# A change to a kernel

A Trainium2 kernel in Tile. Each change is traced through the code before it is run; then its result is given, and at the end why.

## The inputs

From the reference program:

~~~python
D_MODEL = 1024
BATCH = 1
SEQ = 2048
DEPTH = 1
GRID_W = 64
CTX_LEN = 256
EPS = 1e-6
HGRN_HEADS = 4
HGRN_DK = 128
HGRN_DV = 128
HGRN_W = HGRN_HEADS * HGRN_DK
HGRN_VW = HGRN_HEADS * HGRN_DV
HGRN_CHUNK = 64
SGU_HEADS = 4
SGU_HEAD_DIM = 128
SGU_W = SGU_HEADS * SGU_HEAD_DIM
SGU_CHUNK = 128
ROWS_PER_CHUNK = SGU_CHUNK // GRID_W
MIX_W = HGRN_VW + SGU_W
IN_W = 3 * HGRN_W + 2 * HGRN_VW + 2 * SGU_W
SPLIT_POINTS = (HGRN_W, 2 * HGRN_W, 3 * HGRN_W, 3 * HGRN_W + HGRN_VW,
                3 * HGRN_W + 2 * HGRN_VW, 3 * HGRN_W + 2 * HGRN_VW + SGU_W)
N_GROUPS = 4
EXPERTS_PER_GROUP = 8
N_EXPERTS = N_GROUPS * EXPERTS_PER_GROUP
TOP_K = 2
D_EXPERT = 512
MOE_BLOCK = 128
kernel_name = 'hybrid_hgrn2_sgu_hmoe_dit'
_first_inputs = setup_inputs
_narrow_inputs = setup_inputs
~~~

The reference program's inputs, by name, type and shape:

~~~text
x: float32 [1, 2048, 1024]
c: float32 [1, 1024]
ctx: float32 [1, 256, 1024]
c_ctx: float32 [1024]
norm1: float32 [1, 1024]
norm2: float32 [1, 1024]
w_mod: float32 [1, 1024, 6144]
b_mod: float32 [1, 6144]
w_in: float32 [1, 1024, 3584]
lb_logits: float32 [1, 2, 512]
hgrn_norm: float32 [1, 512]
sgu_norm: float32 [1, 512]
sgu_w: float32 [1, 4, 128, 128]
sgu_b: float32 [1, 4, 128]
w_out: float32 [1, 1024, 1024]
w_group: float32 [1, 1024, 4]
b_group: float32 [1, 4]
w_router: float32 [1, 1024, 32]
b_router: float32 [1, 32]
w_gate: float32 [1, 32, 1024, 512]
w_up: float32 [1, 32, 1024, 512]
w_down: float32 [1, 32, 512, 1024]
final_norm: float32 [1024]
~~~

## The kernel

This version passes the check below. Parts that the changes do not touch are left out, as marked.

~~~python
from contextlib import ExitStack, nullcontext
import concourse.bass as bass
import concourse.tile as tile
from concourse import mybir
from concourse.masks import make_identity
F32 = mybir.dt.float32
F32R = mybir.dt.float32r
BF16 = mybir.dt.bfloat16
I32 = mybir.dt.int32
U8 = mybir.dt.uint8
AF = mybir.ActivationFunctionType
ALU = mybir.AluOpType
AX = mybir.AxisListType
PSUM = bass.MemoryType.PSUM
DRAM = bass.MemoryType.DRAM
P = 128
D = 1024
KD = D // P
T = 2048
NT = T // P
NB = T // 512
TC = 256
W = 512
H = 4
C = 64
NG = 4
NE = 32
EPS = 1e-6
MINB, MAXB, STEP = T * 2 // P, T * 2 // P + NE - 1, 4
NJ = MAXB + 3
EXP_AND_LN = 6
LAG = 2
CQ, CZF, CZB, CI, CG, CU, CV = (512 * n for n in range(7))
class Mixer:
    def __init__(self, tc, ctx, I, dram):
        self.tc, self.nc, self.I, self.ctx = tc, tc.nc, I, ctx
        self.dram = dram
    def split(self, hi, lo, src, hi_eng="act"):
        nc = self.nc
        if hi_eng == "act":
            nc.scalar.activation(hi, src, AF.Copy)
        else:
            nc.vector.tensor_copy(hi, src)
        nc.vector.tensor_tensor(lo, src, hi.bitcast(F32), op=ALU.subtract)
    def mm3(self, ps, sh, sl, mh, ml, nk):
        nc = self.nc
        for k in range(nk):
            nc.tensor.matmul(ps, sh(k), mh(k), start=k == 0, stop=False)
            nc.tensor.matmul(ps, sh(k), ml(k), start=False, stop=False)
            nc.tensor.matmul(ps, sl(k), mh(k), start=False, stop=k == nk - 1)
    def rstd(self, out, ss, n, pool):
        nc = self.nc
        ms = pool.tile(list(out.shape), F32, tag="ms", name="ms", bufs=2)
        nc.vector.tensor_scalar(ms, ss, 1.0 / n, EPS, op0=ALU.mult, op1=ALU.add)
        nc.gpsimd.tensor_tensor(out, ms, self.nhalf[: out.shape[0]].to_broadcast(list(out.shape)), op=ALU.pow)
    def constants(self):
        nc, I = self.nc, self.I
        cp = self.cp = self.ctx.enter_context(self.tc.tile_pool(name="cp", bufs=1))
        self.ident = cp.tile([P, P], F32, name="ident")
        make_identity(nc, self.ident)
        self.nhalf = cp.tile([P, 1], F32, name="nhalf")
        nc.gpsimd.memset(self.nhalf, -0.5)
        self.epsc = cp.tile([P, 1], F32, name="epsc")
        nc.gpsimd.memset(self.epsc, EPS)
        self.ones = cp.tile([P, P], F32, name="ones")
        nc.gpsimd.memset(self.ones, 1.0)
        self.onesr = cp.tile([P, P], F32R, name="onesr")
        nc.vector.tensor_copy(self.onesr, self.ones)
        self.colT = cp.tile([P, 44], F32, name="colT")
        self.silT = cp.tile([P, KD, 2], F32, name="silT")
        self.A1 = cp.tile([P, KD, 2], F32, name="A1")
        self.B1 = cp.tile([P, KD, 2], F32, name="B1")
    def columns(self, mp):
        nc, I = self.nc, self.I
        rows = mp.tile([44, P], F32, name="rows")
        nc.sync.dma_start(rows[0:8], I["c"].rearrange("o (k p) -> (o k) p", p=P))
        nc.sync.dma_start(rows[8:16], I["c_ctx"].rearrange("(k p) -> k p", p=P))
        nc.sync.dma_start(rows[16:24], I["norm1"].rearrange("o (k p) -> (o k) p", p=P))
        nc.sync.dma_start(rows[24:28], I["hgrn_norm"].rearrange("o (k p) -> (o k) p", p=P))
        nc.sync.dma_start(rows[28:44], I["b_mod"][:, : 2 * D].rearrange("o (k p) -> (o k) p", p=P))
        ps = self.psum("t1")
        nc.tensor.transpose(ps[:, :44], rows, self.ident[:44, :44])
        nc.vector.tensor_copy(self.colT, ps[:, :44])
        nc.scalar.activation(self.silT.rearrange("p k j -> p j k"), ps[:, :16].rearrange("p (j k) -> p j k", j=2), AF.Silu)
    def modulation(self, mp, norm):
        nc, I = self.nc, self.I
        acc = [self.psum("mm") for _ in range(3)]
        last = mp.tile([P, 2, 512], F32, name="last")
        x, up = [], []
        pt = self.psum("t1")
        for k in range(KD):
# ... lines 92 to 95 left out
            w = mp.tile([P, 4, 512], F32, name="wmod", bufs=6)
# ... lines 97 to 118 left out
        row = mp.tile([2, 1536], F32, name="modrow")
# ... lines 120 to 126 left out
        m = mp.tile([P, 2 * KD, 2], F32, name="modT")
# ... lines 128 to 132 left out
    def psum(self, tag):
        t = self.pp.tile([P, 512], F32, tag=tag, name="ps_" + tag, bufs=self.pbufs[tag])
        return t
    def h_norm(self, pool, src):
        nc = self.nc
        x = pool.tile([P, D], F32, tag="x", name="x", bufs=3)
        nc.sync.dma_start(x, src)
        h = pool.tile([P, KD, P], F32, tag="h", name="h", bufs=3)
        st = pool.tile([P, 2], F32, tag="xst", name="xst", bufs=3)
        nc.scalar.activation(h.rearrange("p k t -> p (k t)"), x, AF.Square, accum_out=st[:, 0:1])
        self.rstd(st[:, 1:2], st[:, 0:1], D, pool)
        nc.vector.tensor_scalar_mul(x, x, st[:, 1:2])
        return x, h
    def h_up(self, x, h, tags=("t0", "t0")):
        ps = [self.psum(tag) for tag in tags]
        for k in range(KD):
            self.nc.tensor.transpose(ps[k // 4][:, k % 4 * P : (k % 4 + 1) * P], x[:, k * P : (k + 1) * P], self.ident)
        return ps, h
# ... lines 151 to 163 left out
    def w_nat(self, pool, c0, pieces=4):
        nc = self.nc
        hi, lo = [], []
        def more():
            g = len(hi)
            st = pool.tile([P, 2, W], F32, tag="wst", name="wst", bufs=2)
            nc.sync.dma_start(st, self.I["w_in"][0, g * 256 : (g + 1) * 256, c0 : c0 + W].rearrange("(k p) n -> p k n", p=P))
            hi.append(pool.tile([P, 2, W], F32R, tag=f"wnh{g}", name="wnh", bufs=1))
            lo.append(pool.tile([P, 2, W], F32R, tag=f"wnl{g}", name="wnl", bufs=1))
            self.split(hi[g], lo[g], st)
        for _ in range(pieces):
            more()
        return (lambda k: hi[k // 2][:, k % 2]), (lambda k: lo[k // 2][:, k % 2]), more
    def context(self, xp, cp, np_, prepare):
        nc, I, tc = self.nc, self.I, self.tc
        cth = cp.tile([P, KD, TC], F32R, name="cth")
        ctl = cp.tile([P, KD, TC], F32R, name="ctl")
        tri = cp.tile([P, 2, P], F32, name="tri")
# ... lines 182 to 186 left out
        with tc.tile_pool(name="mod", bufs=1, reuse_waits="tile") as mp:
# ... lines 188 to 196 left out
        def project(t, wh, wl):
            ps = self.psum("mm")
            self.mm3(ps, lambda k: cth[:, k, ts[t]], lambda k: ctl[:, k, ts[t]], wh, wl, KD)
            return ps
        def gates(di, wh, wl):
            for t in range(2):
                ps = project(t, wh, wl)
                z = zs[di, t] = cp.tile([P, W], F32, name=f"z{di}{t}")
                nc.vector.tensor_copy(z, ps)
                e = cp.tile([P, W], F32, tag="e", name="e", bufs=1)
                nc.scalar.activation(e, z, AF.Abs)
                with tc.issue_after(self.exp_and_ln()) if (di, t) == (0, 0) else nullcontext():
                    nc.scalar.activation(e, e, AF.Exp, scale=-1.0)
                nc.scalar.activation(e, e, AF.Ln, bias=1.0)
                lf = lfs[di, t] = cp.tile([P, W], F32, name=f"lf{di}{t}")
                nc.vector.scalar_tensor_tensor(lf, z, 0.0, e, op0=ALU.min, op1=ALU.subtract)
        def keys(di):
            for t in range(2):
                ps = self.psum("t1")
                other = (t == 0) if di == 0 else (t == 1)
                nc.tensor.matmul(ps, tri[:, di], lfs[di, t], start=True, stop=not other)
                if other:
                    nc.tensor.matmul(ps, self.ones, lfs[di, 1 - t], start=False, stop=True)
                k = zs[di, t]
                nc.vector.tensor_tensor(k, lfs[di, t], k, op=ALU.subtract)
                nc.vector.tensor_add(k, k, ps)
                nc.scalar.activation(k, k, AF.Exp)
        def state(di):
            ps = self.psum("t1")
            for h in range(H):
                s = slice(h * P, (h + 1) * P)
                for t in range(2):
                    nc.tensor.matmul(ps[:, s], zs[di, t][:, s], ic[t][:, s], start=t == 0, stop=t == 1)
            s0 = lfs[di, 0]
            nc.vector.tensor_copy(s0, ps)
            nc.sync.dma_start(self.s0_d[:, di], s0)
        gates(0, wh, wl)
        wh, wl, _ = self.w_nat(np_, CZB)
# ... lines 235 to 237 left out
        wh, wl, _ = self.w_nat(np_, CI)
        prepare(1)
        for t in range(2):
            ps = project(t, wh, wl)
            ic.append(cp.tile([P, W], F32, name=f"ic{t}"))
            nc.scalar.activation(ic[t], ps, AF.Copy)
        return wh, wl, (lambda: keys(1), lambda: state(0), lambda: state(1))
    def context_and_natural(self, hp):
        nc, I, tc = self.nc, self.I, self.tc
        self.hTh, self.hTl = [], []
        def latents(n):
            pool = hp.enter_context(tc.tile_pool(name=f"hp{n}", bufs=1, side="right", reuse_waits="tile"))
            self.hp.append(pool)
            for b in range(2 * n, 2 * n + 2):
                self.hTh.append(pool.tile([P, KD, 512], F32R, tag=f"hTh{b}", name=f"hTh{b}", bufs=1))
                self.hTl.append(pool.tile([P, KD, 512], F32R, tag=f"hTl{b}", name=f"hTl{b}", bufs=1))
        self.hp = []
        with tc.tile_pool(name="nat", bufs=1, reuse_waits="tile") as np_:
            with tc.tile_pool(name="xp", bufs=1, reuse_waits="tile") as xp:
                def prepare(t):
                    if t == 0:
                        latents(0)
                    b, s = t // 4, slice(t % 4 * P, (t % 4 + 1) * P)
                    self.h_down(*self.h_up(*self.h_norm(xp, I["x"][0, t * P : (t + 1) * P])), 0, self.hTh[b][:, :, s], self.hTl[b][:, :, s])
                with ExitStack() as cs:
                    cp = cs.enter_context(tc.tile_pool(name="ctxp", bufs=1, reuse_waits="tile"))
                    wh, wl, rest = self.context(xp, cp, np_, prepare)
                    for t in range(NT):
# ... lines 266 to 268 left out
                        i = xp.tile([P, W], F32, tag="i", name="i", bufs=2)
# ... lines 270 to 280 left out
            with tc.tile_pool(name="vp", bufs=1, reuse_waits="tile") as vp:
                gn = vp.tile([P, W], F32, name="gn")
                nc.sync.dma_start(gn, I["sgu_norm"].to_broadcast([P, W]))
                sb = vp.tile([P, W], F32, name="sb")
                nc.sync.dma_start(sb, I["sgu_b"].rearrange("o h i -> o (h i)").to_broadcast([P, W]))
                ws = vp.tile([P, H, P], F32, name="ws")
                nc.sync.dma_start(ws, I["sgu_w"][0].rearrange("h i j -> i h j"))
                wsT = vp.tile([P, H, P], F32, name="wsT")
# ... lines 289 to 293 left out
                def values(t):
                    ps = self.natural(t, wh, wl)
                    v = vp.tile([P, W], F32, tag="v", name="v", bufs=3)
                    nc.scalar.activation(v, ps, AF.Gelu_apprx_tanh)
                    sq = vp.tile([P, W], F32, tag="sq", name="sq", bufs=1)
                    st = vp.tile([P, 2], F32, tag="vst", name="vst", bufs=2)
                    nc.scalar.activation(sq, v, AF.Square, accum_out=st[:, 0:1])
                    self.rstd(st[:, 1:2], st[:, 0:1], W, vp)
                    nc.vector.scalar_tensor_tensor(v, v, st[:, 1:2], gn, op0=ALU.mult, op1=ALU.mult)
                    return v
                def mixing(t, v):
                    pm = self.psum("t1")
                    for h in range(H):
                        hs = slice(h * P, (h + 1) * P)
                        nc.tensor.matmul(pm[:, hs], v[:, hs], wsT[:, h], start=True, stop=True)
                    m = vp.tile([P, W], F32, tag="m", name="m", bufs=2)
                    nc.vector.tensor_add(m, pm, sb)
                    out = self.mix_d[t // 4][:, :, t % 4 * P : (t % 4 + 1) * P]
                    nc.sync.dma_start(out.rearrange("h d t -> d h t"), m.rearrange("p (h t) -> p h t", h=H))
# ... lines 313 to 321 left out
                self.q(0, wq, vp.tile([P, W], F32, tag="v", name="qo", bufs=3))
                mixing(NT - 1, before)
    def natural(self, t, wh, wl):
        b, s = t // 4, slice(t % 4 * P, (t % 4 + 1) * P)
        ps = self.psum("mm")
        self.mm3(ps, lambda k: self.hTh[b][:, k, s], lambda k: self.hTl[b][:, k, s], wh, wl, KD)
        return ps
    def w_col(self, c0, pool=None, tags=None):
        nc = self.nc
        if pool:
            st, hi, lo = (pool.tile([P, KD, P], t, tag=n, name="wq", bufs=1) for n, t in zip(tags, (F32, F32R, F32R)))
# ... lines 333 to 335 left out
        st = self.wp.tile([P, KD, P], F32, tag="cst", name="cst", bufs=1)
        nc.sync.dma_start(st, self.I["w_in"][0, :, c0 : c0 + P].rearrange("(k p) n -> p k n", p=P))
        hi = self.wp.tile([P, KD, P], F32R, tag="chi", name="chi", bufs=2)
        lo = self.wp.tile([P, KD, P], F32R, tag="clo", name="clo", bufs=2)
        self.split(hi, lo, st)
        return hi, lo
    def project(self, w, b):
        hi, lo = w
        ps = self.psum("mm")
        self.mm3(ps, lambda k: hi[:, k], lambda k: lo[:, k], lambda k: self.hTh[b][:, k], lambda k: self.hTl[b][:, k], KD)
        return ps
    def q_phase(self):
        nc = self.nc
        with self.tc.tile_pool(name="qp", bufs=2, reuse_waits="tile") as qp:
            late = self.late_modulation(qp)
            for n in range(1, H * NB - LAG):
                for _ in range(3):
                    next(late, None)
                self.q(n)
            for _ in late:
                pass
    def q(self, n, wq=None, q=None):
        h, b = n // NB, n % NB
        if n == 1 or n and b == 0:
            self.wq = self.w_col(CQ + h * P)
        ps = self.project(wq or self.wq, b)
        if q is None:
            q = self.wp.tile([P, 512], F32, tag="gate", name="qo", bufs=2)
        self.nc.scalar.activation(q, ps, AF.Copy)
        self.nc.sync.dma_start(self.q_d[h][b], q)
    def hgrn(self):
# ... lines 367 to 369 left out
        with tc.tile_pool(name="zc", bufs=1, reuse_waits="tile") as zc, ExitStack() as after:
            rmask = zc.tile([P, 8, C + 1], F32, name="rmask")
            nc.vector.memset(rmask, 1.0)
            nc.vector.memset(rmask[:, :, 0:1], 0.0)
            zp = after.enter_context(tc.tile_pool(name="zp", bufs=2, reuse_waits="tile"))
            lf = zc.tile([P, 8, C + 1], F32, name="lf")
            sc = [zc.tile([P, 4, P], F32, name=f"sc{n}") for n in range(2)]
# ... lines 377 to 384 left out
            for n in range(len(blocks) + 2):
# ... lines 386 to 388 left out
                if 0 < n <= len(blocks):
                    x = blocks[n - 1]
                    if x.first:
                        state = zp.tile([P, P], F32, name="s0", bufs=2)
# ... lines 393 to 412 left out
    def exp_and_ln(self):
        nc = self.nc
        ACT = mybir.EngineType.Activation
        load = mybir.InstLoadActFuncSet(name=nc.get_next_instruction_name(), act_func_set_id=EXP_AND_LN, engine=ACT)
        with self.tc.issue_after([i for i in nc.cur_bb.bb.instructions if i.engine == ACT][-1]):
            nc.scalar.add_instruction(load)
        return load
    def masks(self, pool, masks):
        nc = self.nc
        def new(shape, name, dt=F32):
            return pool.tile(shape, dt, name=name)
        key, end = new([P, 2], "key", I32), new([P, 2], "end", I32)
# ... lines 425 to 428 left out
        nc.vector.tensor_scalar(end, key, 6, None, op0=ALU.arith_shift_right)
# ... lines 430 to 438 left out
        one, m = new([P, 2, C], "onem"), new([P, 3, 2, 2, C], "maskf")
# ... lines 440 to 452 left out
    def gate(self, n):
        nc = self.nc
        part, h, b = n // NB % 2, n // (2 * NB), n % NB
        if part:
            b = (3, 1, 2, 0)[b] if h == H - 1 else NB - 1 - b
        if n % NB == 0:
            self.wg = self.w_col((CU, CG)[part] + h * P)
        ps = self.project(self.wg, b)
        a = self.wp.tile([P, 512], F32, tag="gate", name="gate", bufs=2)
        nc.scalar.activation(a, ps, AF.Copy)
        nc.sync.dma_start(self.g_d[b][(1, 0)[part]][h], a)
    def split_w_out(self, pool, k):
        st, hi, lo = (pool.tile([P, D], t, name="wo" + n, bufs=1) for n, t in (("s", F32), ("h", F32R), ("l", F32R)))
        self.nc.sync.dma_start(st, self.I["w_out"][0, k * P : (k + 1) * P])
        self.split(hi, lo, st)
        for n, x in enumerate((hi, lo)):
            self.nc.sync.dma_start(self.wo_d[n][k // 4][k % 4], x.bitcast(F32))
    def w_out(self, m):
        b = NB - 1 - m
        hi, lo = (self.hp[1].tile([P, 4, D], F32R, tag=f"hT{x}{b}", name=f"wo{x}{m}", bufs=1) for x in "hl")
        for n, x in enumerate((hi, lo)):
            self.nc.gpsimd.dma_start(x, self.wo_d[n][m].rearrange("k p n -> p k n"))
        self.wo.extend((hi[:, k], lo[:, k]) for k in range(4))
    def mixed(self, m):
        nc = self.nc
        b, s = m // 2, slice(m % 2 * 256, (m % 2 + 1) * 256)
        yz = self.hp[0].tile([P, 2, KD, 256], F32, tag=f"hTh{m % 2}", name="yz", bufs=1)
        y, z = yz[:, 0], yz[:, 1]
        for part in range(2):
# ... lines 482 to 484 left out
        for part in (0, 1) if m % 2 else (1, 0):
            nc.scalar.activation(y[:, 4 * part : 4 * part + 4], y[:, 4 * part : 4 * part + 4], (AF.Silu, AF.Gelu_apprx_tanh)[part])
        nc.vector.tensor_mul(y, y, z)
        yp = self.hp[0].tile([P, 2, KD, 256], F32R, tag=f"hTl{m % 2}", name="yp", bufs=1)
        self.split(yp[:, 0], yp[:, 1], y)
        return yp[:, 0], yp[:, 1]
    def late_modulation(self, lm):
        nc, I = self.nc, self.I
        for n, name in ((2, "g1"), (3, "b2"), (4, "a2"), (5, "g2")):
            acc = lm.tile([P, D], F32, name="acc", bufs=1)
            for k in range(KD):
                w = lm.tile([P, D], F32, name="wm")
# ... lines 497 to 503 left out
            out = lm.tile([1, D], F32, name="row", bufs=1)
# ... lines 505 to 510 left out
            if name == "a2":
                w = lm.tile([1, D], F32, name="n2", bufs=1)
# ... lines 513 to 515 left out
    def row(self, pool, name):
        r = pool.tile([P, D], F32, name="row_" + name, bufs=1)
        self.nc.sync.dma_start(r, self.rows_d[name].to_broadcast([P, D]))
        return r
    def router(self, lg):
        nc, I = self.nc, self.I
        wr = lg.tile([P, KD, NG + NE], F32, name="wr")
        nc.sync.dma_start(wr[:, :, :NG], I["w_group"][0].rearrange("(k p) n -> p k n", p=P))
        nc.sync.dma_start(wr[:, :, NG:], I["w_router"][0].rearrange("(k p) n -> p k n", p=P))
        lb = lg.tile([P, NG + NE], F32, name="lb")
        nc.sync.dma_start(lb[:, :NG], I["b_group"].to_broadcast([P, NG]))
        nc.sync.dma_start(lb[:, NG:], I["b_router"].to_broadcast([P, NE]))
        rows = lg.tile([2 * KD, P], F32, name="ab")
# ... lines 529 to 533 left out
        ab = lg.tile([P, 2 * KD], F32, name="abT")
        nc.vector.tensor_copy(ab, ps[:, : 2 * KD])
        ps, shift = self.psum("t2"), lg.tile([1, NG + NE], F32, name="shift")
# ... lines 537 to 543 left out
    def output_projection(self, op, lg):
        nc, I = self.nc, self.I
# ... lines 546 to 548 left out
        with self.tc.tile_pool(name="os", bufs=2, reuse_waits="tile") as os_:
            rows = {"g1": self.row(os_, "g1")}
            loads, evac = [], []
            def project(t, y, between):
                x = os_.tile([P, D], F32, name="x")
                loads.append(nc.sync.dma_start(x, I["x"][0, t * P : (t + 1) * P]).ins)
                yh, yl = (v[:, :, t % 2 * P : (t % 2 + 1) * P] for v in y)
                h = os_.tile([P, D], F32, name="h", bufs=2)
                if len(rows) == 1:
                    rows.update((n, self.row(os_, n)) for n in ("a2", "b2"))
                st = os_.tile([P, 3], F32, name="ost")
                fs = [slice(f * 512, (f + 1) * 512) for f in range(2)]
                for f, s in enumerate(fs):
                    ps = self.psum("mm")
                    for k in range(KD):
# ... lines 564 to 567 left out
                        nc.tensor.matmul(ps, yl[:, k], wh[k][:, s], start=False, stop=k == KD - 1)
                    evac.append(nc.vector.tensor_mul(h[:, s], ps, rows["g1"][:, s]).ins)
                    nc.vector.tensor_add(x[:, s], x[:, s], h[:, s])
                    nc.scalar.activation(h[:, s], x[:, s], AF.Square, accum_out=st[:, f : f + 1])
# ... lines 572 to 574 left out
                def normed(parts=(0, 1)):
                    for s in [fs[f] for f in parts]:
                        nc.vector.scalar_tensor_tensor(h[:, s], x[:, s], st[:, 2:3], rows["a2"][:, s], op0=ALU.mult, op1=ALU.mult)
                        nc.vector.tensor_add(h[:, s], h[:, s], rows["b2"][:, s])
                    if 1 in parts:
                        (nc.sync if t else nc.gpsimd).dma_start(self.h_d[t * P : (t + 1) * P], h)
                return x, st[:, 2:3], normed
            def columns(x, xT, g):
                ps = self.psum("t0")
                for k in range(4):
                    nc.tensor.transpose(ps[:, k * P : (k + 1) * P], x[:, (4 * g + k) * P : (4 * g + k + 1) * P], self.ident)
                nc.scalar.activation(xT[:, 4 * g : 4 * g + 4].rearrange("p k t -> p (k t)"), ps, AF.Copy)
            def logits(t, xT, rstd):
                ps = self.psum("t2")
                for k in range(KD):
                    nc.tensor.matmul(ps[:, : NG + NE], xT[:, k], wr[:, k], start=k == 0, stop=k == KD - 1)
                nc.vector.scalar_tensor_tensor(op[:, t], ps[:, : NG + NE], rstd, lb, op0=ALU.mult, op1=ALU.add)
            def mixed_next(m):
                with ExitStack() as behind:
                    for i in (self.tail, evac[1], *(loads[-1:] if m < 6 else ())):
                        behind.enter_context(self.tc.issue_after(i))
                    return self.mixed(m)
            done, chosen = None, None
            for m in reversed(range(NT // 2)):
# ... lines 599 to 601 left out
                for t in (2 * m + 1, 2 * m):
                    xT = os_.tile([P, KD, P], F32, name="xT")
                    def between(k, x):
                        if k == 0 and done:
                            columns(done[0], done[1], 1)
                        if k:
                            columns(x, xT, 0)
                            if done:
                                logits(t + 1, *done[1:])
                            if chosen:
                                next(chosen, None)
                    x, rstd, normed = project(t, y, between)
                    if done is None:
                        self.y[6] = mixed_next(6)
                        next(router, None)
                    normed(*() if t else ((0,),))
                    if t == 13:
                        with self.tc.issue_after(evac[-1]):
                            self.routing_start(lg)
                    done = x, xT, rstd
                    if t % 4 == 3 and t < NT - 1 or t == 1:
                        chosen = self.choose(op, t + 1, 4 if t > 1 else 2, os_)
                        next(chosen)
            columns(done[0], done[1], 1)
            logits(0, *done[1:])
            chosen = self.choose(op, 0, 2, os_)
            with self.tc.issue_after(next(chosen)):
                normed((1,))
            next(chosen, None)
            self.routing(lg, os_)
    def routing_start(self, rt):
        nc = self.nc
        def new(shape, name, dt=F32, **iota):
            x = rt.tile([P] + list(shape), dt, name=name)
            if iota:
                nc.gpsimd.iota(x, allow_small_or_imprecise_dtypes=True, **iota)
            return x
        R = self.R = {
            "new": new,
            "iota": new([NE], "iota", pattern=[[1, NE]], base=0, channel_multiplier=0),
            "blocks": new([64], "iob", pattern=[[1, 64]], base=0, channel_multiplier=0),
            "rows": new([P], "ior", pattern=[[1, P]], base=0, channel_multiplier=0),
            "tok": new([NT], "tok", pattern=[[P, NT]], base=1, channel_multiplier=1),
            "row": new([1], "row", pattern=[[0, 1]], base=0, channel_multiplier=1),
            "before": new([P], "before"),
            "sums": new([NT + 1, NE], "sums"),
            "pick": new([2, NT, NE], "pick"),
            "w": new([2, NT], "w"),
            "blk": new([2, NT], "blk"),
            "at": new([2, NT, P], "at"),
        }
        nc.gpsimd.memset(R["before"], 1.0)
        nc.gpsimd.affine_select(out=R["before"], in_=R["before"], compare_op=ALU.is_gt, fill=0.0, base=0, pattern=[[1, P]], channel_multiplier=-1)
        nc.vector.memset(R["sums"][:, NT], 0.0)
        R["turn"] = rt.tile([1, NJ], F32, name="turn")
        nc.gpsimd.iota(R["turn"], pattern=[[1, NJ]], base=0, channel_multiplier=0, allow_small_or_imprecise_dtypes=True)
# ... lines 658 to 662 left out
    def choose(self, L, t0, tn, tp):
        nc, R = self.nc, self.R
        ts = slice(t0, t0 + tn)
        def new(shape, name, dt=F32):
            return tp.tile([P] + list(shape), dt, name=name, bufs=1)
        def bc(x, shape, at):
            return x.unsqueeze(at).to_broadcast([P] + list(shape))
        def first_max(vals, n, name, c):
            m = new([tn], name + "m")
            nc.vector.tensor_reduce(m, vals, axis=AX.X, op=ALU.max)
            nc.vector.tensor_tensor(c, vals, bc(m, [tn, n], 2), op=ALU.is_lt)
            nc.vector.scalar_tensor_tensor(c, c, 64.0, bc(R["iota"][:, :n], [tn, n], 1), op0=ALU.mult, op1=ALU.add)
            i = new([tn], name + "i")
            nc.vector.tensor_reduce(i, c, axis=AX.X, op=ALU.min)
            nc.vector.tensor_tensor(c, bc(R["iota"][:, :n], [tn, n], 1), bc(i, [tn, n], 2), op=ALU.is_equal)
            return m
# ... lines 679 to 683 left out
        gmask = new([tn, NE], "gmask", I32)
        nc.vector.tensor_copy(gmask.rearrange("p t (g e) -> p t g e", g=NG), gsel.unsqueeze(3).to_broadcast([P, tn, NG, NE // NG]))
        nc.vector.copy_predicated(cand, gmask, le)
        o1, o2 = (R["pick"][:, s, ts] for s in range(2))
# ... lines 688 to 697 left out
        nc.tensor.matmul(ps[:, : tn * NE], R["before"], f(oh), start=True, stop=False)
        nc.tensor.matmul(ps[:, : tn * NE], self.ones, f(R["sums"][:, t0 + 1 : t0 + tn + 1]), start=False, stop=True)
        tmp = new([2, tn, NE], "tmp")
        nc.vector.tensor_tensor(tmp, R["pick"][:, :, ts], ps[:, : tn * NE].rearrange("p (t e) -> p t e", e=NE).unsqueeze(1).to_broadcast([P, 2, tn, NE]), op=ALU.mult)
        place = new([2, tn], "place")
        nc.vector.tensor_reduce(place, tmp, axis=AX.X, op=ALU.add)
# ... lines 704 to 708 left out
        nc.vector.scalar_tensor_tensor(rw, R["blk"][:, :, ts], -float(P), place, op0=ALU.mult, op1=ALU.add)
        nc.vector.tensor_tensor(R["at"][:, :, ts], R["rows"].unsqueeze(1).unsqueeze(1).to_broadcast([P, 2, tn, P]), rw.unsqueeze(3).to_broadcast([P, 2, tn, P]), op=ALU.is_equal)
        e = new([tn, NG], "e")
        nc.vector.tensor_tensor(e, lg, bc(gm, [tn, NG], 2), op=ALU.subtract)
# ... lines 713 to 721 left out
    def routing(self, rt, rv):
        nc, R, S = self.nc, self.R, self.tab
# ... lines 724 to 732 left out
        end = new([NE], "end")
# ... lines 734 to 745 left out
        nc.vector.tensor_scalar(ge, end, at_, None, op0=ALU.is_le)
# ... lines 747 to 750 left out
        ex = rt.tile([1, NJ], I32, name="ex")
        exg = rt.tile([1, NJ], I32, name="exg")
# ... lines 753 to 755 left out
        nc.vector.scalar_tensor_tensor(S["expert"], exg, float(NE // NG), ex, op0=ALU.mult, op1=ALU.add)
        blk, late = R["blk"], new([2, NT], "late")
        pl = self.psum("t0")
        for t in reversed(range(0, NT, 4)):
            ts = slice(t, t + 4)
            b, l = blk[:, :, ts], late[:, :, ts]
            tmp = rv.tile([P, 2, 4, NE], F32, name="starts", bufs=2)
            nc.vector.tensor_tensor(tmp, R["pick"][:, :, ts], start.unsqueeze(1).unsqueeze(1).to_broadcast([P, 2, 4, NE]), op=ALU.mult)
            nc.vector.tensor_reduce(l, tmp, axis=AX.X, op=ALU.add)
            nc.vector.tensor_tensor(b, b, l, op=ALU.add)
            nc.vector.tensor_scalar(l, b, half[:, 0:1], half[:, 1:2], op0=ALU.is_ge, op1=ALU.mult)
            nc.vector.scalar_tensor_tensor(b, b, 2.0, l, op0=ALU.mult, op1=ALU.add)
            v = rv.tile([P, 2, 2, 4, 64], F32, tag="xT", name="v", bufs=2)
            wide = lambda x: x.unsqueeze(3).to_broadcast([P, 2, 4, 64])
            nc.vector.tensor_tensor(v[:, 1], R["blocks"].unsqueeze(1).unsqueeze(1).to_broadcast([P, 2, 4, 64]), wide(b), op=ALU.is_equal)
            nc.vector.tensor_tensor(v[:, 0], v[:, 1], wide(R["tok"][:, ts].unsqueeze(1).to_broadcast([P, 2, 4])), op=ALU.mult)
            nc.vector.tensor_tensor(v[:, 1], v[:, 1], wide(R["w"][:, :, ts]), op=ALU.mult)
            for s in range(2):
                for n in range(4):
                    nc.tensor.matmul(pl[:, :P], R["at"][:, s, t + n], v[:, :, s, n], start=t + n == NT - 4 and s == 0, stop=t + n == 3 and s == 1)
        nc.vector.tensor_scalar(exg, R["turn"], end[0:1, NE - 1 : NE], None, op0=ALU.is_lt)
        nc.vector.tensor_tensor(S["fresh"][:, 2:], S["expert"][:, 2:], S["expert"][:, : NJ - 2], op=ALU.not_equal)
        nc.vector.tensor_tensor(S["fresh"][:, 2:], S["fresh"][:, 2:], exg[:, 2:], op=ALU.mult)
        nc.vector.tensor_copy(S["count"], end[0:1, NE - 1 : NE])
        free = new([64], "free")
        nc.vector.tensor_scalar(free, pl[:, :64], 0.0, float(T + 1), op0=ALU.is_equal, op1=ALU.mult)
        nc.vector.scalar_tensor_tensor(S["index"], free, -1.0, pl[:, :64], op0=ALU.add, op1=ALU.add)
        nc.vector.tensor_copy(S["weight"], pl[:, 64:P])
    def experts(self, mp, sp, pp):
        nc, tc, I = self.nc, self.tc, self.I
        S = self.tab
        xg = [mp.tile([P, D], F32, name=f"xg{n}") for n in range(2)]
        for x in xg:
            nc.gpsimd.memset(x, 0.0)
        acts = [mp.tile([P, 512], F32, name=f"a{n}") for n in range(2)]
        rows = [[sp.tile([P, KD, P], F32R, name=f"x{x}{n}") for x in "hl"] for n in range(2)]
        parts = [[[sp.tile([P, 2, D], F32R, name=f"w{x}{s}{n}") for n in range(2)] for s in range(2)] for x in "hl"]
        g2 = self.row(sp, "g2")
        stage = [[[sp.tile([P, 2, D], F32, name=f"st{s}{part}{n}") for n in range(2)] for part in range(3)] for s in range(2)]
        SP = mybir.EngineType.SP
        pin = tc.keep_in_program_order
        self.last = None
        def load(j, part):
            here = any(i is self.last for i in nc.cur_bb.bb.instructions)
            with tc.issue_after(self.last) if here else nullcontext():
                e = 0 if j == 0 else nc.values_load(S["expert"][0:1, j : j + 1], engines=[SP], min_val=0, max_val=NE - 1)
                cond = {} if j < 2 else {"cond": nc.values_load(S["fresh"][0:1, j : j + 1], engines=[SP], min_val=0, max_val=1) > 0}
                src = I[("w_gate", "w_up", "w_down")[part]][0, bass.ds(e, 1)].rearrange("o (g k p) n -> (o p) g k n", g=2, p=P)
                for n, st in enumerate(stage[j % 2][part]):
                    if part < 2:
                        st = st.rearrange("p k (m n) -> p (k m) n", m=2)
                    dma = nc.sync.dma_start(st, src[:, n], **cond)
                    if (j, part, n) == (1, 1, 1):
                        tc.add_manual_dep(dma.ins, self.got.name, mybir.DependencyInfo(mybir.DependencyClass.Sync, mybir.DependencyReason.DATA), reason="rows first")
            self.last = dma.ins
        place = {}
        def weights(j, part):
            hi, lo = (x[place[j, part]] for x in parts)
            if part < 2:
                pick = lambda x: lambda k: x[k // 4][:, k % 4 // 2, k % 2 * 512 : (k % 2 + 1) * 512]
            else:
                pick = lambda x: lambda k, f: x[k // 2][:, k % 2, f * 512 : (f + 1) * 512]
            return pick(hi), pick(lo)
        def high(j, part, n):
            at = place.setdefault((j, part), len(place) % 2)
            pin(nc.scalar.activation(parts[0][at][n], stage[j % 2][part][n], AF.Copy))
        def low(j, part, n, end=None):
            at = place[j, part]
            hi, lo = (x[at][n] for x in parts)
            pin(nc.vector.tensor_tensor(lo, stage[j % 2][part][n], hi.bitcast(F32), op=ALU.subtract))
            if n == 1 and (end is None or j + 2 <= end):
                load(j + 2, part)
        def split(hi, lo, src):
            pin(nc.scalar.activation(hi, src, AF.Copy))
            pin(nc.vector.tensor_tensor(lo, src, hi.bitcast(F32), op=ALU.subtract))
        def fetch(j):
            if j <= MAXB:
                rows = bass.IndirectOffsetOnAxis(ap=S["index"][:, j : j + 1], axis=0)
                dma = nc.gpsimd.indirect_dma_start(xg[j % 2], None, self.h_d[:, :], rows, bounds_check=T - 1, oob_is_err=False)
                self.got = dma.ins
        def turn(x, tag, hi, lo):
            n = x.shape[1] // P
            ps = pp.tile([P, n, P], F32, name=tag, bufs=1)
            for k in range(n):
                pin(nc.tensor.transpose(ps[:, k], x[:, k * P : (k + 1) * P], self.ident))
            split(hi, lo, ps)
        def turn_rows(j):
            turn(xg[j % 2], "turn_x", *rows[j % 2])
        def turn_act(a):
            act = [mp.tile([P, 4, P], F32R, tag="a" + x, name="a" + x, bufs=2) for x in "hl"]
            turn(a, "turn_a", *act)
            return act
        def bank():
            return pp.tile([P, 512], F32, name="bank", bufs=3)
        def product(j, part, ks, ps):
            (hi, lo), (xh, xl) = weights(j, part), rows[j % 2]
            for k in ks:
                for n, (m, w) in enumerate(((xh, hi), (xh, lo), (xl, hi))):
                    pin(nc.tensor.matmul(ps, m[:, k], w(k), start=k == n == 0, stop=k == KD - 1 and n == 2))
        def down(j, act, ks, ps):
            hi, lo = weights(j, 2)
            for k in ks:
                for f in range(2):
                    for n, (m, w) in enumerate(((act[0], hi), (act[0], lo), (act[1], hi))):
                        pin(nc.tensor.matmul(ps[:, f], m[:, k], w(k, f), start=k == n == 0, stop=k == 3 and n == 2))
        def collect(j, ps, y=None):
            y = mp.tile([P, D], F32, tag="y", name="y", bufs=1) if y is None else y
            pin(nc.vector.scalar_tensor_tensor(y, ps.rearrange("p f n -> p (f n)"), S["weight"][:, j : j + 1], g2, op0=ALU.mult, op1=ALU.mult))
            rows = bass.IndirectOffsetOnAxis(ap=S["index"][:, j : j + 1], axis=0)
            nc.gpsimd.indirect_dma_start(self.acc_d[:, :], rows, y, None, bounds_check=T - 1, oob_is_err=False, compute_op=ALU.add)
        def sums():
            return pp.tile([P, 2, 512], F32, name="sums", bufs=1)
        def steps(js, end=None):
            for j in js:
                a = acts[j % 2]
                if end is None:
                    fetch(j + 2)
                pg = bank()
                product(j, 0, range(4), pg)
                if j:
                    high(j - 1, 2, 0)
                    high(j - 1, 2, 1)
                    low(j - 1, 2, 0, end)
                    act = turn_act(acts[(j - 1) % 2])
                    low(j - 1, 2, 1, end)
                if end is not None:
                    yield
                product(j, 0, range(4, KD), pg)
                if j:
                    high(j, 1, 0)
                    low(j, 1, 0, end)
                    pin(nc.scalar.activation(a, pg, AF.Silu))
                high(j, 1, 1)
                low(j, 1, 1, end)
                if not j:
                    pin(nc.scalar.activation(a, pg, AF.Silu))
                if j:
                    pd = sums()
                    down(j - 1, act, range(2), pd)
                    if j != end:
                        turn_rows(j + 1)
                    down(j - 1, act, range(2, 4), pd)
                    collect(j - 1, pd)
                else:
                    turn_rows(j + 1)
                pu = bank()
                product(j, 1, range(KD), pu)
                if j != end:
                    high(j + 1, 0, 0)
                    low(j + 1, 0, 0, end)
                    high(j + 1, 0, 1)
                    pin(nc.vector.tensor_mul(a, a, pu))
                    low(j + 1, 0, 1, end)
                else:
                    for n in range(2):
                        high(j, 2, n)
                        low(j, 2, n, end)
                    pin(nc.vector.tensor_mul(a, a, pu))
                if j + 1 == end:
                    yield
        def finish(j):
            a, b = j % 2, 1 - j % 2
            at = 1 - place[j, 0]
            for k in ((j - 1, 2), (j, 1), (j + 1, 0), (j, 2), (j + 1, 1), (j + 1, 2)):
                place[k] = at
                at = 1 - at
            work = steps(range(j, j + 2), j + 1)
            next(work)
            free = [stage[a][0][0], stage[a][0][1], stage[a][1][0], stage[a][1][1], stage[b][0][0], stage[b][0][1], stage[a][2][0], stage[a][2][1]]
            xs = [t[:, n] for t in free for n in range(2)]
            (scale, square), (y, _) = (tuple(t[:, n] for n in range(2)) for t in stage[b][1])
            load = lambda ts: [nc.sync.dma_start(xs[t], self.acc_d[t * P : (t + 1) * P]) for t in ts]
            stores, begun = [], []
            def norm(x, then):
                rstd = mp.tile([P, 3], F32, tag="rstd", name="rstd", bufs=4)
                pin(nc.scalar.activation(square, x, AF.Square, accum_out=rstd[:, 0:1]))
                pin(nc.vector.tensor_scalar(rstd[:, 1:2], rstd[:, 0:1], 1.0 / D, EPS, op0=ALU.mult, op1=ALU.add))
                nc.gpsimd.tensor_tensor(rstd[:, 2:3], rstd[:, 1:2], self.nhalf, op=ALU.pow)
                begun.append((x, rstd, then))
                if len(begun) > 1:
                    end()
            def end():
                x, rstd, then = begun.pop(0)
                pin(nc.vector.scalar_tensor_tensor(x, x, rstd[:, 2:3], scale, op0=ALU.mult, op1=ALU.mult))
                then(x)
            def store(t):
                return lambda x: stores.append(nc.sync.dma_start(self.out[0, t * P : (t + 1) * P], x).ins)
            def changed(j):
                return bass.IndirectOffsetOnAxis(ap=S["index"][:, j : j + 1], axis=0)
            def replace(j):
                def then(x):
                    dma = nc.gpsimd.indirect_dma_start(self.out[0], changed(j), x, None, bounds_check=T - 1, oob_is_err=False).ins
                    for i in stores:
                        tc.add_manual_dep(dma, i.name, mybir.DependencyInfo(mybir.DependencyClass.Sync, mybir.DependencyReason.DATA), reason="all rows first")
                    stores[:] = [dma]
                return then
            next(work)
            load(range(12))
            next(work)
            load(range(12, NT))
            for _ in work:
                pass
            nc.sync.dma_start(scale, I["final_norm"].unsqueeze(0).to_broadcast([P, D]))
            act = turn_act(acts[b])
            pd = sums()
            down(j + 1, act, range(4), pd)
            for t in range(4):
                norm(xs[t], store(t))
            collect(j + 1, pd, y)
            for n in range(2):
                nc.gpsimd.indirect_dma_start(xg[n], None, self.acc_d[:, :], changed(j + n), bounds_check=T - 1, oob_is_err=False)
            for t in range(4, NT):
                norm(xs[t], store(t))
            for n in range(2):
                norm(xg[n], replace(j + n))
            end()
        def run(work):
            for _ in work:
                pass
        for part in range(3):
            load(0, part)
        place[0, 0] = 0
        for n in range(2):
            split(parts[0][0][n], parts[1][0][n], stage[0][0][n])
        fetch(0)
        high(0, 1, 0)
        low(0, 1, 0)
        turn_rows(0)
        for part in range(3):
            load(1, part)
        load(2, 0)
        fetch(1)
        run(steps(range(MINB - 2)))
        with ExitStack() as behind:
            last = {i.engine: i for i in nc.cur_bb.bb.instructions}
# ... lines 991 to 993 left out
        def rest(j):
            if j + 2 >= MAXB:
                finish(j)
                return
            with tc.If(count > j + 2) as more:
                run(steps(range(j, j + STEP)))
                rest(j + STEP)
            with more.Else():
                finish(j)
        rest(MINB - 2)
class Block:
    def __init__(self, mx, zp, n, h, di, b, rmask, tri, lf, sc):
        self.mx, self.nc, self.zp, self.h, self.di, self.b = mx, mx.nc, zp, h, di, b
        self.rmask, self.tri, self.lf, self.sc = rmask, tri, lf, sc
        self.first = n % NB == 0
        self.clear = n % NB < 2
        self.order = range(8) if di == 0 else range(7, -1, -1)
    def keys_and_queries(self):
# ... lines 1012 to 1015 left out
        q = zp.tile([P, 512], F32, tag="q", name="q", bufs=1)
# ... lines 1017 to 1026 left out
        a = zp.tile([P, 512], F32, name="a", bufs=1)
        nc.scalar.activation(a, z, AF.Abs)
        nc.scalar.activation(a, a, AF.Exp, scale=-1.0)
        nc.scalar.activation(a, a, AF.Ln, bias=1.0)
        nc.vector.scalar_tensor_tensor(lf[:, :, inc], z3, 0.0, a.rearrange("p (c t) -> p c t", t=C), op0=ALU.min, op1=ALU.subtract)
        cum = zp.tile([P, 8, C + 1], F32, name="cum", bufs=1)
        cumf, maskf, lff = (t.rearrange("p c t -> p (c t)") for t in (cum, self.rmask, lf))
        nc.vector.tensor_tensor_scan(cumf[:, turned], maskf, lff[:, turned], 0.0, op0=ALU.mult, op1=ALU.add)
        r = zp.tile([P, 8, C + 1], F32, name="r", bufs=1)
        nc.vector.tensor_tensor(r, cum, cum[:, :, mid : mid + 1].to_broadcast([P, 8, C + 1]), op=ALU.subtract)
        g = zp.tile([P, 3, 8], F32, name="g", bufs=2)
        nc.vector.tensor_copy(g[:, 0], cum[:, :, mid])
# ... lines 1039 to 1041 left out
        A, B = (0, 1) if fwd else (1, 0)
        pick = lambda x, c: x.rearrange("p (j c) -> p j c", c=2)[:, :, c]
        wide = lambda x, c: pick(x, c).unsqueeze(2).to_broadcast([P, 4, C])
        both = self.both = zp.tile([P, 4], F32, name="both")
        nc.vector.tensor_mul(both, pick(g[:, 2], A), pick(g[:, 2], B))
        qx = self.qx = zp.tile([P, 512], F32, name="qx")
        kx = self.kx = zp.tile([P, 512], F32, name="kx")
        kp = self.kp = zp.tile([P, 512], F32, name="kp", bufs=1)
        qp = self.qp = zp.tile([P, 512], F32, name="qp", bufs=3)
        ka = self.ka = zp.tile([P, 4, C], F32, name="ka", bufs=1)
        qb = self.qb = zp.tile([P, 4, C], F32, name="qb", bufs=1)
# ... lines 1053 to 1055 left out
        m = zp.tile([P, 8, C], F32, tag="a", name="km", bufs=1)
        nc.vector.tensor_tensor(m, r[:, :, exc], z3, op=ALU.add)
        quarters = lambda x: x.rearrange("p (a m) -> p a m", a=2)
        mf = quarters(m.rearrange("p c t -> p (c t)"))
        nc.scalar.activation(quarters(kx)[:, :, :P], mf[:, :, :P], AF.Exp, scale=-1.0)
        odd = lambda x: x[:, :, P:].rearrange("p a (q t) -> p a q t", q=4)
        nc.scalar.activation(odd(quarters(kx))[:, :, ::-1], odd(mf), AF.Exp, scale=-1.0)
        nc.scalar.activation(qx3, r[:, :, inc], AF.Exp)
        ke = self.ke = zp.tile([P, 256], F32, name="ke", bufs=1)
# ... lines 1065 to 1077 left out
    def keys(self, x, c):
        return x.rearrange("p (a m t) -> p a m t", m=4, t=C)[:, :, 1:3] if c else x.rearrange("p (a m t) -> p a m t", m=4, t=C)[:, :, 0:4:3]
    def scores_and_states(self, state):
# ... lines 1081 to 1083 left out
        iv = self.iv = zp.tile([P, 4, P], F32, name="iv")
# ... lines 1085 to 1104 left out
        kt = zp.tile([P, 4, P], F32, tag="kt", name="kt", bufs=1)
# ... lines 1106 to 1110 left out
        part = lambda x: x.rearrange("p (j t) -> p j t", t=C)
# ... lines 1112 to 1116 left out
        for j in range(4) if fwd else reversed(range(4)):
            self.states[j] = state
            new = zp.tile([P, P], F32, name="state", bufs=9)
            nc.vector.scalar_tensor_tensor(new, state, self.both[:, j : j + 1], pu[:, j * P : (j + 1) * P], op0=ALU.mult, op1=ALU.add)
            state = new
        return state
    def outputs(self):
        nc, mx, zp, h, b = self.nc, self.mx, self.zp, self.h, self.b
        fwd = self.di == 0
        o = self.o = zp.tile([P, 512], F32, name="o")
# ... lines 1127 to 1138 left out
    def norm(self):
        if self.di == 0:
            return
        nc, mx, zp, h, b, o = self.nc, self.mx, self.zp, self.h, self.b, self.o
        sq = zp.tile([P, 512], F32, tag="a", name="sq", bufs=1)
        nc.scalar.activation(sq, o, AF.Square)
        sh, sl = (zp.tile([P, 512], F32R, tag=t, name="sq" + t, bufs=1) for t in ("q", "kt"))
        mx.split(sh, sl, sq)
        pn = mx.psum("t2")
        nc.tensor.matmul(pn, mx.onesr, sh, start=True, stop=False)
        nc.tensor.matmul(pn, mx.onesr, sl, start=False, stop=True)
        nc.scalar.activation(sq, pn, AF.Ln, scale=1.0 / P, bias=mx.epsc)
        nc.scalar.activation(sq, sq, AF.Exp, scale=-0.5)
        nc.vector.scalar_tensor_tensor(o, o, mx.colT[:, 24 + h : 25 + h], sq, op0=ALU.mult, op1=ALU.mult)
        (nc.gpsimd if h == H - 1 else nc.sync).dma_start(mx.n_d[b][h], o)
def layer(tc, ctx, I, out=None):
    nc = tc.nc
    dram = ctx.enter_context(tc.tile_pool(name="dram", bufs=1, space=DRAM))
    M = Mixer(tc, ctx, I, dram)
    M.out = out
    M.i_d = [dram.tile([4, P, W], F32, name=f"i_d{b}") for b in range(NB)]
    M.mix_d = [dram.tile([H, P, 512], F32, name=f"mix_d{b}") for b in range(NB)]
    M.q_d, M.o_d = ([[dram.tile([P, 512], F32, name=f"{n}_d{h}{b}") for b in range(NB)] for h in range(H)] for n in "qo")
    M.n_d = [dram.tile([H, P, 512], F32, name=f"n_d{b}") for b in range(NB)]
    M.wo_d = [[dram.tile([4, P, D], F32, name=f"wo{x}_d{m}") for m in range(2)] for x in "hl"]
    M.g_d = [[dram.tile([H, P, 512], F32, name=f"{n}_d{b}") for n in "gu"] for b in range(NB)]
    M.h_d = dram.tile([T, D], F32, name="h_d")
    M.acc_d = dram.tile([T, D], F32, name="acc_d")
    M.rows_d = {n: dram.tile([1, D], F32, name=n + "_d") for n in ("g1", "a2", "b2", "g2")}
    M.constants()
    M.s0_d = dram.tile([P, 2, W], F32, name="s0_d")
    M.pbufs = {"mm": 3, "t0": 2, "t1": 2, "t2": 1}
    left = ExitStack()
    def pool(name, **kw):
        return tc.tile_pool(name=name, reuse_waits="tile", **kw)
    with tc.tile_pool(name="pp", bufs=1, space=PSUM) as pp:
        M.pp = pp
        hp = ExitStack()
        with pool("ms", bufs=1) as ms:
            M.tris = [ms.tile([P, 3 * 4 * C], U8, name=f"masks{di}") for di in range(2)]
# ... lines 1179 to 1184 left out
        M.tab = {
            "index": tab.tile([P, 64], I32, name="index"), "weight": tab.tile([P, 64], F32, name="weight"),
            "expert": tab.tile([1, NJ], I32, name="expert"), "fresh": tab.tile([1, NJ], I32, name="fresh"), "count": tab.tile([1, 1], I32, name="count"),
        }
        with pool("lg", bufs=1, side="right") as lg:
            L = lg.tile([P, NT, NG + NE], F32, name="L")
# ... lines 1191 to 1195 left out
_INS = ['x', 'c', 'ctx', 'c_ctx', 'norm1', 'norm2', 'w_mod', 'b_mod', 'w_in', 'lb_logits', 'hgrn_norm', 'sgu_norm',
        'sgu_w', 'sgu_b', 'w_out', 'w_group', 'b_group', 'w_router', 'b_router', 'w_gate', 'w_up', 'w_down', 'final_norm']
_OUT = (1, T, D)
def kernel(**inputs):
# ... lines 1200 to 1204 left out
    for name in _INS:
        a = np.ascontiguousarray(inputs[name])
        arrays["in_" + name] = a
        aps[name] = nc.dram_tensor("in_" + name, a.shape, mybir.dt.from_np(a.dtype), kind="ExternalInput").ap()
    out = nc.dram_tensor("out", _OUT, F32, kind="ExternalOutput").ap()
# ... lines 1210 to 1214 left out
~~~

## The check

Each version is built for the chip and then run in the instruction-level simulator with its race detector on. The run must end, and the outputs must be finite and agree with the reference within bounds. A version can fail by a data race, a semaphore race, a deadlock, NaN or inf, wrong values, a read of memory that it has not written, or a refusal by the build. The simulator fills memory that was never written with NaN and refuses most reads of bytes that still belong to an earlier tile. Tile gives a tile its slot at its first write; tiles of one tag take their slots in the order in which the code first writes them, while other ready work may be reordered; a deadlock over slots is found when the kernel is built. The race detector takes semaphore waits and drains, with what follows from them, as order. Queue order serves between TensorE's matmuls and transposes, except in the row-tile case below; on another engine it does not order a compute instruction's write after an earlier compute instruction's read, whatever the distance. It also counts as data races, when nothing orders them, two engines on one PSUM bank and 32-partition quadrant, reads included; two matmuls from different row tiles of one tiling mode into one bank and quadrant; and two Pool instructions in which different Q7 cores both read or both write the same 16 partitions, the cores being counted from each operand's start partition. A wait on an engine's compute instruction covers its earlier compute instructions. Most reads of SBUF or PSUM bytes last written under another tensor's name are refused, padding included.

## Change 1, to the kernel above

~~~diff
--- before.py
+++ after.py
@@ -913,6 +913,9 @@
                     pin(nc.vector.tensor_mul(a, a, pu))
                 if j + 1 == end:
                     yield
+        def run(work):
+            for _ in work:
+                pass
         def finish(j):
             a, b = j % 2, 1 - j % 2
             at = 1 - place[j, 0]
@@ -920,19 +923,18 @@
                 place[k] = at
                 at = 1 - at
             work = steps(range(j, j + 2), j + 1)
-            next(work)
-            free = [stage[a][0][0], stage[a][0][1], stage[a][1][0], stage[a][1][1], stage[b][0][0], stage[b][0][1], stage[a][2][0], stage[a][2][1]]
-            xs = [t[:, n] for t in free for n in range(2)]
-            (scale, square), (y, _) = (tuple(t[:, n] for n in range(2)) for t in stage[b][1])
+            free = [t[:, n] for s, part in ((a, 0), (a, 1), (b, 0), (a, 2), (b, 1), (b, 2)) for t in stage[s][part] for n in range(2)]
+            scale, xs, (y, _, square, _) = free[0], free[1 : NT + 1], free[-4:]
+            nc.sync.dma_start(scale, I["final_norm"].unsqueeze(0).to_broadcast([P, D]))
             load = lambda ts: [nc.sync.dma_start(xs[t], self.acc_d[t * P : (t + 1) * P]) for t in ts]
-            stores, begun = [], []
+            stores, replaced, begun = [], [], []
             def norm(x, then):
                 rstd = mp.tile([P, 3], F32, tag="rstd", name="rstd", bufs=4)
                 pin(nc.scalar.activation(square, x, AF.Square, accum_out=rstd[:, 0:1]))
                 pin(nc.vector.tensor_scalar(rstd[:, 1:2], rstd[:, 0:1], 1.0 / D, EPS, op0=ALU.mult, op1=ALU.add))
                 nc.gpsimd.tensor_tensor(rstd[:, 2:3], rstd[:, 1:2], self.nhalf, op=ALU.pow)
                 begun.append((x, rstd, then))
-                if len(begun) > 1:
+                if len(begun) > 2:
                     end()
             def end():
                 x, rstd, then = begun.pop(0)
@@ -947,15 +949,17 @@
                     dma = nc.gpsimd.indirect_dma_start(self.out[0], changed(j), x, None, bounds_check=T - 1, oob_is_err=False).ins
                     for i in stores:
                         tc.add_manual_dep(dma, i.name, mybir.DependencyInfo(mybir.DependencyClass.Sync, mybir.DependencyReason.DATA), reason="all rows first")
-                    stores[:] = [dma]
+                    for i in replaced:
+                        tc.declare_no_dep(dma, i.name, reason="rows of both blocks get the same values")
+                    replaced.append(dma)
                 return then
             next(work)
-            load(range(12))
             next(work)
-            load(range(12, NT))
-            for _ in work:
-                pass
-            nc.sync.dma_start(scale, I["final_norm"].unsqueeze(0).to_broadcast([P, D]))
+            load(range(11))
+            next(work)
+            load(range(11, 15))
+            run(work)
+            load(range(15, NT))
             act = turn_act(acts[b])
             pd = sums()
             down(j + 1, act, range(4), pd)
@@ -969,9 +973,7 @@
             for n in range(2):
                 norm(xg[n], replace(j + n))
             end()
-        def run(work):
-            for _ in work:
-                pass
+            end()
         for part in range(3):
             load(0, part)
         place[0, 0] = 0
~~~

### Trace

1. The diff, hunk by hunk.
- Hunk 1: `run` moves above `finish`; no instruction changes.
- Hunk 2: the first `next(work)` moves down. `free` becomes 24 halves `[P, D]` of `stage[s][part][n]`; `scale`, `xs`, `y`, `square` get new halves; the `scale` DMA moves to the top of `finish`; `norm` keeps three `rstd` tiles (bufs=4) open instead of two.
- Hunk 3: `stores` no longer becomes `[dma]`; `declare_no_dep` between the two indirect scatters into `self.out[0]`. The `acc_d` loads are regrouped as 0..10, 11..14, 15, each one yield later.
- Hunk 4: a second `end()`; the old `run` goes.

2. The mapping. Each (s, part) gives 4 entries: tile 0 half 0, tile 0 half 1, tile 1 half 0, tile 1 half 1.
- free[0..3] = stage[a][0], [4..7] = stage[a][1], [8..11] = stage[b][0], [12..15] = stage[a][2], [16..19] = stage[b][1], [20..23] = stage[b][2].
- `scale` = free[0]; xs[t] = free[t+1]: xs0..2 in (a,0), xs3..6 in (a,1), xs7..10 in (b,0), xs11..14 in (a,2), xs15 = stage[b][1][0][:,0].
- `y` = stage[b][2][0][:,0], `square` = stage[b][2][1][:,0].
All 16 + 3 entries are distinct, F32, SBUF, and keep the names of the stage tiles.

3. Does `scale` overwrite weights still needed? stage[a][0] holds part 0 of block j. It is consumed by `high(j + 1, 0, n)`/`low(j + 1, 0, n)` at the end of step j-1, before `finish`. But that `low` with `end is None` runs `load(j + 2, part)` for its own index, i.e. `load(j+2, 0)` into stage[a][0]. With end = j+1, block j+2 is never run in `finish`: step j+1 has `j == end` and skips `high(j + 1, 0, ...)`. The contents are dead, and the earlier DMA and the `scale` DMA write the same tile, so Tile orders them. Nothing later reloads it: `j + 2 <= end` fails for `low(j+1, 0, 1)` and `low(j, ...)`.

4. The yields, with end = j+1.
- Yield 1: step j after `low(j - 1, 2, 1, end)`, which issues `load(j+1, 2)` into stage[b][2], since j+1 <= end.
- Yield 2: end of step j (`j + 1 == end`). By then `low(j, 1, 1)` has read (a,1) and `low(j+1, 0, 1)` has read (b,0). `load(range(11))` fills xs0..10 in (a,0), (a,1), (b,0): all read out.
- Yield 3: step j+1 after `high/low(j, 2, n)` read (a,2). `load(range(11, 15))` fills exactly (a,2).
- `run(work)`: `high/low(j+1, 1, n)` read (b,1); the else branch `high(j, 2, n)`/`low(j, 2, n)` reads (b,2). Then xs15 is loaded into (b,1), and `square` and `y` are first written in `norm` and `collect` afterwards.
Every overwrite follows the last read in program order on a tracked tile.

5. Are the `acc_d` contents read at a consistent point? `collect(j-1)` lies in step j before yield 2, so every load follows it, as before. `collect(j)` lies after yield 3: xs0..14 precede it, xs15 follows it. Tokens 1920..2047 therefore get block j's addend early. Rows touched by block j or j+1 are gathered again after `collect(j + 1, pd, y)` into `xg[n]` and rewritten by `replace`, so the early value in those rows is overwritten and untouched rows are equal either way. The load and the accumulate share the tile `acc_d`, which gives Tile the edge; xs15 is the first load placed between `collect(j)` and `collect(j+1)`.

6. Slots of `rstd`. norm 0 and norm 1 leave `begun` at 1 and 2; norm 2 makes 3 and ends xs0; norm 3 ends xs1. Norm k allocates while k-2 and k-1 are open: 3 live of 4 slots. Slot k mod 4 was released by end(k-4), pinned during norm k-2. On VectorE the pinned order is ts(k), stt(k-2); Square(k) on ScalarE needs only stt(k-4), which comes earlier. `collect` sits after norm 3 and waits on the matmuls, not on a later norm. No cycle forms.

7. Count of `end()` calls. There are 18 norms; norms 2..17 end items 0..15, and the two trailing `end()` calls end items 16 (`xg[0]`) and 17 (`xg[1]`). Store 15 is appended during norm 17, before `replace(j)` runs, so both scatters carry edges to all 16 stores. `begun` is empty at the close.

8. The removed wait. Before, `stores[:] = [dma]` made scatter j+1 wait with a Sync edge on scatter j. Now the only statement between them is `tc.declare_no_dep(dma, i.name, ...)`. Does any other chain order them?
- Scatter j waits on stt(xg[0]) and the 16 stores; scatter j+1 waits on stt(xg[1]) and the same stores.
- stt(xg[1]) depends on gather 1, Square 17, the pow and `scale`, none of which follows scatter j.
- The sources `xg[0]` and `xg[1]` are different tiles; `S["index"]` is only read.
- Both issue from the GpSimd queue. The Trainium skill, "DMA: Bandwidth & Descriptors", states that the same queue or engine does not order two DMAs, and that only a wait on the completion semaphore does.
Both scatters can be in flight together.

9. Do they write the same bytes? Each token is routed to 2 experts and appears in two blocks. Column j and column j+1 of `index` share a row when one token sits in both blocks. The index column is not the block number alone: `b` is doubled and shifted by `half` in `routing`. The deciding lines of `routing` are partly left out. The change's own reason string, "rows of both blocks get the same values", says that shared rows occur, and the earlier Sync edge covered the same case. With up to 128 tokens per block out of 2048, a few shared tokens are to be expected when the two columns belong to different experts of one group. Free places hold index T (`free` = T+1, plus -1, plus 0) and are skipped by `bounds_check=T - 1`, so padding does not collide.

10. What a shared row means. Both gathers follow `collect(j+1)`, so both copies of the row hold the same sum and normalise to the same 4096 bytes; values stay right. The detector, however, takes only waits and drains, with what follows from them, as order between these two scatters, and their writes to one row of `out` have neither. Whether `declare_no_dep` also exempts the pair from the detector, the Trainium skill does not say; the printed lines show two unordered writers.

11. Remaining places. The `scale` DMA keeps its operand form and queue. No tile or PSUM bank is added. `declare_no_dep` takes an instruction and a name, like `add_manual_dep`; its definition is not printed.

12. Weighing. Buffer reuse (steps 3 and 4), the `acc_d` read points (5), slots (6) and the `end()` count (7) close. The one open fault is the write-after-write on `self.out[0]` between the scatters of `replace(j)` and `replace(j+1)`: unordered on every schedule, overlapping whenever the last two columns share a token. It escapes only if these inputs give no shared token or the declaration is honoured by the detector. The forecast is a data race on the output rows at the end of the run.

Verdict before the run: it fails with a data race (chance of passing: 40 in 100).

### Result

The version failed with a data race.

~~~text
RaceCondition: Single-core race (core 0)
WRITE(out) without proper synchronization with prior op WRITE(out) that updates DMASW3_49 to 288, but this WRITE only waited on DMASW3_49 >= 208. Both are SDMA packets (numbered per (queue, engine) ring, over the whole run, in the order their producers registered them): prior is packet #107 on SWDGE queue 0 (qPoolDynamic) engine 11; current is packet #108 on SWDGE queue 0 (qPoolDynamic) engine 1: different SDMA engines of one queue, and nothing but a waited semaphore orders packets across engines. Remedy: wait the earlier DMA's semaphore before issuing the later one, or keep every packet of on [cut]
Prior Instruction I-23394 :  PL DMACopy wait:S[DVE_49]>=2274 out=[dt.float32@out_set:[[1024, 2048], [1, 1024]]] in=[dt.float32@xg0_9919_set:[[1024, 128], [1, 1024]], dt.int32@index_7867_set+46:[[64, 128], [1, 1]], R[Pool_val_2047_23392]] queue=qPoolDynamic mode=Copy oob_is_err=False cce_op=AluOpType.bypass single_packet=False ant_dge_precooked=False  update:S[DMASW3_49]+=16
Current Instruction I-23398 :  PL DMACopy wait:S[DVE_49]>=2275 out=[dt.float32@out_set:[[1024, 2048], [1, 1024]]] in=[dt.float32@xg1_9920_set:[[1024, 128], [1, 1024]], dt.int32@index_7867_set+47:[[64, 128], [1, 1]], R[Pool_val_2047_23396]] queue=qPoolDynamic mode=Copy oob_is_err=False cce_op=AluOpType.bypass single_packet=False ant_dge_precooked=False  update:S[DMASW4_49]+=16
~~~

## Trying a fix

Steps 8 and 12 found this fault. The prior write, I-23394, scatters `xg0` by index column 46 and raises DMASW3_49 to 288; the current I-23398 scatters `xg1` by column 47 after waiting only for 208. The repair restores that Sync edge and drops the declaration.

~~~diff
--- before.py
+++ after.py
@@ -928,5 +928,5 @@
             nc.sync.dma_start(scale, I["final_norm"].unsqueeze(0).to_broadcast([P, D]))
             load = lambda ts: [nc.sync.dma_start(xs[t], self.acc_d[t * P : (t + 1) * P]) for t in ts]
-            stores, replaced, begun = [], [], []
+            stores, begun = [], []
             def norm(x, then):
                 rstd = mp.tile([P, 3], F32, tag="rstd", name="rstd", bufs=4)
@@ -950,7 +950,5 @@
                     for i in stores:
                         tc.add_manual_dep(dma, i.name, mybir.DependencyInfo(mybir.DependencyClass.Sync, mybir.DependencyReason.DATA), reason="all rows first")
-                    for i in replaced:
-                        tc.declare_no_dep(dma, i.name, reason="rows of both blocks get the same values")
-                    replaced.append(dma)
+                    stores[:] = [dma]
                 return then
             next(work)
~~~

The second scatter now waits for the first one's completion, and through it for all 16 stores, since store 15 is appended before the first `replace` runs. No cycle arises, because nothing in the first scatter needs the second. The early `scale` load, the new halves and the three open `rstd` tiles stay; a fault there could have been hidden, but steps 3 to 7 hold. A pass is likely. Chance of passing: 90 in 100.

The patched version passed the check.

The run confirms that the two scatters are now ordered for the detector and that the check finds no second fault; the patched version was not run on a chip. It cures the fault for the check, and gives up the overlap of the two scatters that the change wanted. The remapping, regrouped loads and second `end()` were tested only together.

## Why change 1 failed

The rule comes from the message: sharing one queue does not by itself order packets of different SDMA engines. The Trainium skill, "DMA: Bandwidth & Descriptors", agrees. Before the change `stores[:] = [dma]` gave the second scatter a Sync edge on the first; the change removed that line and declared the pair independent with `declare_no_dep`, so the second scatter did not wait for the first.

By the code, both gathers follow `collect(j + 1, pd, y)` and get the same `norm`, so a shared row receives identical bytes from both scatters.

On a chip. Only the checker objects to this; by the code and the pages no harm to the result on a chip follows (not run).

The trace in hindsight. The forecast was right. Step 8 decided it: no chain orders scatter j+1 after scatter j, and a shared queue gives no order. Step 1 is false where it says the regrouped `acc_d` loads come "each one yield later": counting the `next(work)` that moved down, the first two groups still follow yields 2 and 3, and only loads 11 and 15 move later. The slip did not affect the verdict. Step 9 rested on left-out lines of `routing` and a guess at shared tokens; steps 10 and 11 on the unprinted definition of `declare_no_dep`. The failing run settles the detector's part: it treats the two scatters as overlapping writes of `out`, and the declaration does not exempt them. The patched version keeps the buffer remapping, regrouped loads and second `end()`, which supports steps 3 to 7 in the simulator.

To carry over. When a change declares two DMAs independent with `declare_no_dep`, check whether their destinations can share rows: equal values and a common queue do not count as order, and for writes that overlap across SDMA engines the race detector still demands an order that rests on a wait for the first DMA's completion, direct or through what follows from it.
